# A change to a kernel

A Trainium2 kernel in raw Bass. Each change is traced through the code before it is run; then its result is given, and at the end why.

## The inputs

From the reference program:

~~~python
D_MODEL = 1024
BATCH = 1
SEQ = 256
DEPTH = 1
CHUNK = 64
N_META = 16
N_HEADS = 8
HEAD_DIM = 64
V_HEAD_DIM = 2 * HEAD_DIM
ATT_QK = N_HEADS * 2 * HEAD_DIM
ATT_V = N_HEADS * V_HEAD_DIM
CONV_CH = D_MODEL
CONV_K = 31
D_FF = 2816
FFN_CONV_K = 3
QB = 128
NEG_INF = -1e30
IN_COLS = 2 * ATT_QK + ATT_V + 2 * CONV_CH + 2 * D_MODEL
N_MEM = 256
EPS = 1e-6
NEG = -1e30
A_HEADS = 16
A_HEAD_DIM = 64
A_WIDTH = A_HEADS * A_HEAD_DIM
MOBA_BLOCK = 256
MOBA_TOPK = 3
MOBA_Q_CHUNK = 32
ROPE_THETA = 10000.0
B_HEADS = 8
B_KEY_DIM = 128
B_VAL_DIM = D_MODEL // B_HEADS
B_KEY_WIDTH = B_HEADS * B_KEY_DIM
B_VAL_WIDTH = B_HEADS * B_VAL_DIM
HGRN_CHUNK = 64
X_HEADS = 4
X_HEAD_DIM = D_MODEL // X_HEADS
FFN_HIDDEN = ((8 * D_MODEL + 3 * 256 - 1) // (3 * 256)) * 256
IN_WIDTHS = (A_WIDTH, A_WIDTH, A_WIDTH, B_KEY_WIDTH, B_KEY_WIDTH, B_VAL_WIDTH, B_VAL_WIDTH, D_MODEL, D_MODEL)
IN_WIDTH = A_WIDTH * 3 + B_KEY_WIDTH * 2 + B_VAL_WIDTH * 2 + D_MODEL * 2
def setup_inputs(seed=0):
    out = dict(first_inputs(seed))
    for name, value in second_inputs(seed + 1).items():
        if name != "x":
            out[name + "_2"] = value
    return out
def setup_inputs(seed=0):
    import zlib
    import numpy as np
    out = dict(_drawn_inputs(seed))
    spreads = {}
    factors = {'lambda_k1': 3.355,
     'lambda_q2': 3.542,
     'conv_dw_b': 3.691,
     'conv_ln_b': 6.857,
     'ffn_dw_b': 3.499,
     'norm_mix_g_2': 5.071,
     'hgrn_lb_logits_2': 3.103,
     'hgrn_norm_g_2': 8.0,
     'norm_x_g_2': 8.0,
     'norm_mem_g_2': 8.0,
     'norm_ffn_g_2': 16.42,
     'final_norm_g_2': 7.768}
    for name, (base, spread) in spreads.items():
        noise = np.random.default_rng([zlib.crc32(name.encode()), seed]).standard_normal(out[name].shape)
        drawn = base * np.exp(spread * noise) if base else spread * noise
        out[name] = __import__('jax').numpy.asarray(drawn.astype(out[name].dtype))
    for name, factor in factors.items():
        out[name] = (out[name] * factor).astype(out[name].dtype)
    return out
~~~

## The kernel

This version passes the check below. Parts that the changes do not touch are left out, as marked.

~~~python
from contextlib import ExitStack
import concourse.bass as bass
from concourse import mybir
F32 = mybir.dt.float32
F32R = mybir.dt.float32r
I32 = mybir.dt.int32
ALU = mybir.AluOpType
ACT = mybir.ActivationFunctionType
AX = mybir.AxisListType.X
P = 128
D = 1024
KB = D // P
SEQ = 256
META = 16
T1 = META + SEQ
LEAD = 2
Q0 = META - LEAD
TQ = T1 - Q0
# ... lines 19 to 21 left out
TAPS = 31
# ... lines 23 to 29 left out
LEVELS = (64, 32, 16, 8, 4, 2, 1)
RING = 8
KEY_SCALE = 0.5 * P ** -0.5
# ... lines 33 to 40 stand in the diff
    ("norm_mix_g_2", KB), ("lb_logits", 2 * KB), ("hgrn_norm_g_2", KB), ("norm_x_g_2", KB), ("norm_mem_g_2", KB),
    ("norm_ffn_g_2", KB), ("final_norm_g_2", KB), ("lambdas", 4 * HD), ("ones", P), ("ident", P), ("rotate", P),
    ("inv_freq", 1), ("eps6", 1), ("eps5", 1), ("causal", P), ("level_masks", len(LEVELS) * P),
# ... lines 44 to 50 left out
PHASES = [
    ("heads1", 4, (0, 1, 2, 3, 0, 1, 2, 3), (2,) * 8),
# ... lines 53 to 71 left out
SPLIT = ("heads1", "mem_v", "up1", "up1_end", "down1", "down1_end", "forget", "heads2", "mix_out2", "cross_q", "up2", "up2_end", "down2", "down2_end")
# ... lines 73 to 76 left out
BANKS = {"heads1": (0, 1, 2) * 5 + (1,), "mem_v": (0, 1, 2, 0, 1, 2, 0, 1), "heads2": (0, 1) * 8}
CONV_BANK = 3
DOWN_BANK = 4
class Stream:
    def __init__(self):
        self.at, self.split_at, split = {}, {}, 0
        chunk, done, landed, used = 0, 0, [0] * RING, [0] * 4
        for name, iters, slots, tiles in PHASES:
# ... lines 85 to 87 left out
            elif name.endswith("end"):
# ... lines 89 to 137 left out
class Tally:
    def __init__(self, engine):
        self.engine, self.base, self.inside, self.i, self.body = engine, {}, {}, None, {}
    def before(self, sem, k=1):
        v = self.now(sem)
        (self.base if self.i is None else self.inside)[sem.name] = \
            (self.base if self.i is None else self.inside).get(sem.name, 0 if self.i is not None else credit(sem.name)) + k
        return v
    def next(self, sem, k=1):
        self.before(sem, k)
        return self.now(sem)
    def now(self, sem, but=0):
        v = self.base.get(sem.name, credit(sem.name)) - but
        if self.i is not None:
            v = self.i * self.body.get(sem.name, 0) + (v + self.inside.get(sem.name, 0))
        return v
    def enter(self, loop, i):
        self.i, self.loop, self.inside = i, loop, {}
        self.body = BODY.get((self.engine, loop), {})
    def leave(self, iters):
        check_body(self.engine, self.loop, self.inside, self.body)
        for name, k in self.inside.items():
            self.base[name] = self.base.get(name, credit(name)) + iters * k
        self.i = None
def check_body(engine, loop, found, stated):
    assert found == stated, (engine, loop, found)
def hold(eng, sem, value):
    if not (isinstance(value, int) and value <= 0):
        eng.wait_ge(sem, value)
def blocks_kernel(nc, a):
    ctx = ExitStack()
    with ctx:
# ... lines 170 to 179 left out
        res = sb("res", [P, KB, T1])
        res2 = sb("res2", [P, KB, SEQ])
        xT = sb("xT", [P, KB, T1])
        sq = sb("sq", [P, KB, T1])
        k_mem = sb("k_mem", [P, KB, SEQ])
# ... lines 185 to 191 left out
        root = sb("root", [P, T1])
        rinv = sb("rinv", [P, T1])
        small = sb("small", [P, 96])
        parts = rounded("parts", [P, RING - HIGH, KB * CW], "ring", HIGH * KB * CW)
        x_high = rounded("x_high", [P, KB, T1], "xT")
        x_low = rounded("x_low", [P, KB, TQ], "glu")
        act_high = rounded("act_high", [P, FT, SEQ], "act")
        act_low = rounded("act_low", [P, FT, TQ], "branch")
        x_low1 = rounded("x_low1", [P, KB, T1], "act", KB * SEQ)
        x_low2 = rounded("x_low2", [P, KB, SEQ], "ring", X_SLOT * KB * CW)
        mem_high = rounded("mem_high", [P, KB, SEQ], "act")
        mem_low = rounded("mem_low", [P, KB, SEQ], "res2")
        cross_high = rounded("cross_high", [P, KB, SEQ], "act")
        cross_low = rounded("cross_low", [P, KB, SEQ], "act", KB * SEQ)
        ps = ctx.enter_context(nc.psum_tensor("ps", [P, 8, 512], F32))
# ... lines 207 to 216 left out
        def col(name, j=0, n=1):
            return table[:, AT[name] + j:AT[name] + j + n] if isinstance(j, int) else \
                table[:, bass.ds(j + AT[name], n)]
        ones, ident = col("ones", 0, P), col("ident", 0, P)
# ... lines 221 to 238 left out
        mem = carve(actf, 0, KB, SEQ)
# ... lines 240 to 281 left out
        neg_lam, lam_t, sub_w, spare = small[:, 8:9], small[:, 10:14], small[:, 14:15], small[:, 15:16]
# ... lines 283 to 285 left out
        table_in, res_in, mem_in, pos_in, out_sent = (sem(n) for n in ("table_in", "res_in", "mem_in", "pos_in", "out_sent"))
# ... lines 287 to 289 left out
        bank_full = {b: sem(f"bank_full{b}") for b in range(2, 8)}
        bank_read = {b: sem(f"bank_read{b}") for b in range(2, 8)}
        dve_step, act_step, pool_step = sem("dve_step"), sem("act_step"), sem("pool_step")
        consts_ready = sem("consts_ready")
        squared, rooted, normed = sem("squared"), sem("rooted"), sem("normed")
        added, summed = sem("added"), sem("summed")
# ... lines 296 to 304 left out
        forget_ready, log_ready, cum_ready, lb_exp = sem("forget_ready"), sem("log_ready"), sem("cum_ready"), sem("lb_exp")
# ... lines 306 to 309 left out
        x_high_ready, x_low_ready, hidden_high, hidden_low = (sem(n) for n in ("x_high_ready", "x_low_ready", "hidden_high", "hidden_low"))
# ... lines 311 to 325 left out
        def _(sp):
            for k in range(0, KB, 2):
                sp.dma_start(res[:, k:k + 2, :], a["h_in"][:, k:k + 2, :]).then_inc(res_in, 16)
            for s in [*tile_read, *bank_full.values(), *bank_read.values(), probs_ready, level_ready, decay_ready, conv_ready, *act_ready]:
                sp.sem_inc(s, 1)
            last = [[] for _ in range(RING)]
            def load(phase, i, c, free):
                first, _, _, _, _, slots, _, _ = STREAM.at[phase]
                for sem_, value in free:
                    sp.wait_ge(sem_, value)
                sp.dma_start(ring[:, slots[c], :], a["weights"][i * len(slots) + (first + c)]).then_inc(landed[slots[c]], 16)
            def used(phase, i, c):
# ... lines 338 to 346 stand in the diff
                        for c in range(len(slots)):
                            earlier = [e for e in range(c) if slots[e] == slots[c]]
                            later = [e for e in range(len(slots)) if slots[e] == slots[c]]
                            load(phase, i, c, used(phase, i, earlier[-1]) if earlier else used(phase, i - 1, later[-1]))
# ... lines 351 to 361 left out
            sp.wait_ge(normed, NORMS["out"] * KB + KB)
            sp.dma_start(a["out"], xT[:, :, 0:SEQ]).then_inc(out_sent, 16)
            sp.wait_ge(out_sent, 16)
        @block.tensor
        def _(pe):
            n = Tally("tensor")
            def tile(phase, i, t, moving, width, ready=None):
# ... lines 369 to 373 left out
                for k in range(KB):
                    if ready is not None and t == 0:
# ... lines 376 to 379 left out
            def by_token(phase, i, t, first, src, extra=None):
# ... lines 381 to 385 left out
                if extra:
                    for k in range(KB):
                        pe.matmul(ps[0:extra, b, CW:2 * CW], src(k, 0, extra), ring[:, slot, k * CW:(k + 1) * CW],
                                  start=k == 0, stop=k == KB - 1)
                for k in range(KB):
                    mm = pe.matmul(ps[:, b, 0:CW], src(k, first, P), ring[:, slot, k * CW:(k + 1) * CW],
                                   start=k == 0, stop=k == KB - 1)
                mm.then_inc(tile_done, 1)
            def channel_sum(bank, src, width, ready, order=tuple(range(KB))):
                hold(pe, bank_read[bank], n.now(bank_read[bank]))
                for k in order:
# ... lines 397 to 409 stand in the diff
            def weight_parts(phase, c):
                p = STREAM.parity(phase, c)
                return parts[:, p, :], parts[:, LOW - HIGH + p, :]
# ... lines 413 to 423 left out
            def split_tile(phase, i, t, high_x, low_x, width, first_token=0):
# ... lines 425 to 427 left out
                x = lambda part: lambda k: part[:, k, first_token:first_token + width]
# ... lines 429 to 434 left out
            def split_by_token(phase, i, t, first_token, high_x, low_x, extra=False):
# ... lines 436 to 441 left out
                for start_token, at in ([(0, CW)] if extra else []) + [(first_token, 0)]:
# ... lines 443 to 446 left out
            def split_raw(phase, which, high_x, low_x, width):
                high, low = weight_parts(phase, 0)
                banks = [STREAM.bank(phase, e) for e in range(2)]
                def products(w, x, ks, ready=None, begin=False, end=False):
                    for k in ks:
                        if ready:
                            pe.wait_ge(ready, INPUTS[which] * KB + k + 1)
                        for e in range(2):
                            mm = pe.matmul(ps[:, banks[e], 0:width], w[:, k * CW + e * P:k * CW + e * P + P],
                                           x[:, k, 0:width], start=begin and k == 0, stop=end)
                            if end:
# ... lines 458 to 462 left out
                products(high, high_x, early, x_high_ready, begin=True)
                products(high, low_x, early, x_low_ready)
                norm_sum_of_two(width, which)
                wait_low(phase, 0, 0)
                products(low, high_x, early)
# ... lines 468 to 474 stand in the diff
                    for k in range(KB):
                        if ready:
# ... lines 477 to 483 stand in the diff
                    pe.wait_ge(split_high, STREAM.split(phase, i, c) * 2)
                    for e in range(2):
                        hold(pe, tile_read[banks[e]], STREAM.before(phase, i, 2 * c + e))
                    products((0, 1), high, x_high, begin=True, ready=x_high_ready)
                    wait_low(phase, i, c)
                    products((0, 1), low, x_high)
                    products((0, 1), high, x_low, end=True, ready=x_low_ready)
                    return
# ... lines 492 to 499 stand in the diff
                hold(pe, bank_read[4], n.before(bank_read[4]))
                for m in range(2):
                    mm = pe.matmul(ps[:, 4 + m, 0:width], qT[HD * m:HD * m + HD, h, LEAD + P * i:LEAD + P * i + P],
# ... lines 503 to 511 left out
            def values1(u):
                h = u // 2
                hold(pe, bank_read[6], n.now(bank_read[6]))
                hold(pe, bank_read[7], n.before(bank_read[7]))
                pe.matmul(ps[:, 7, 0:P], v_meta[0:META, h * P:h * P + P], a1M[0:META, :], start=True, stop=False)
                for j in range(u % 2 + 1):
# ... lines 518 to 526 stand in the diff
                    elif t in (4, 5):
                        split_by_token("heads1", i, t, META + P * (t % 2), x_high, x_low1, extra=t == 5)
                    elif t < 10:
                        split_tile("heads1", i, t, x_high, x_low1, T1)
# ... lines 531 to 538 stand in the diff
                    proj(6 + 2 * u)
                    proj(7 + 2 * u)
                    if u >= 1:
# ... lines 542 to 545 left out
                proj(13)
                values1(2)
                turn1(3)
# ... lines 549 to 555 stand in the diff
                    hold(pe, bank_read[4], n.now(bank_read[4]))
                mm = pe.matmul(ps[0:LEAD, 4 + m, h * META:(h + 1) * META], qM[HD * m:HD * m + HD, h, :],
                               kM[HD * m:HD * m + HD, h, :], start=True, stop=True)
            mm.then_inc(bank_full[4], 1)
            def mem_v(t):
                split_by_token("mem_v", 0, t, P * (t % 2), mem_high, mem_low)
# ... lines 562 to 566 left out
            hold(pe, bank_read[6], n.now(bank_read[6]))
# ... lines 568 to 577 left out
            def head_sums(src, width, ready, first=None):
                for b in range(4, 8):
                    hold(pe, bank_read[b], n.before(bank_read[b]))
                    pe.wait_ge(ready, n.next(ready) if first is None else first + b - 3)
                    pe.matmul(ps[:, b, 0:width], ones, src(b - 4), start=True, stop=True).then_inc(bank_full[b], 1)
            pe.wait_ge(conv_ready, 1 + KB)
            channel_sum(CONV_BANK, conv, TQ, conv_ready)
            mem_v(5)
            att_first = n.before(squared, HEADS)
            head_sums(lambda j: sq[:, j, 0:TQ], TQ, squared, att_first)
            pe.wait_ge(centered, KB)
            channel_sum(CONV_BANK, xT, TQ, squared)
            n.before(bank_read[CONV_BANK])
            mem_v(6)
            head_sums(lambda j: sq[:, 4 + j, 0:TQ], TQ, squared, att_first + 4)
            mem_v(7)
            for t in range(8):
                tile("conv_out", 0, t, lambda k: conv[:, k, :], TQ, ready=(conv_act, 1))
            for t in range(8):
                tile("mix_out1", 0, t, lambda k: xT[:, k, 0:TQ], TQ, ready=(mixed, 1))
            norm_sum_of_two(TQ, "ffn1")
            def ffn(up, down, width, count):
                if up == "up1":
                    split_chunk(up, 0, 0, width, first=INPUTS["ffn1"] * KB)
                else:
                    split_raw(up, "ffn2", x_high, x_low, width)
                for c in range(1, 4):
                    split_chunk(up, 0, c, width)
                with pe.Fori(1, 5) as i:
                    for c in range(4):
                        split_chunk(up, i, c, width)
                for c in range(2):
                    split_chunk(up + "_end", 0, c, width)
                def chunk(phase, i, c, first, last):
# ... lines 612 to 783 left out
            def values_x(h):
                hold(pe, bank_read[5], n.now(bank_read[5]))
# ... lines 786 to 792 left out
            for h in range(4):
                if h == 0:
                    split_raw("cross_q", "cross", cross_high, cross_low, SEQ)
                else:
                    split_chunk("cross_q", 0, h, SEQ, x_high=cross_high, x_low=cross_low)
# ... lines 798 to 807 left out
            hold(pe, bank_read[6], n.now(bank_read[6]))
# ... lines 809 to 812 left out
        def _(sc):
            n = Tally("scalar")
            def act_fn(out, src, fn, sem_, **kw):
                ins = sc.activation(out, src, fn, **kw)
                ins.then_inc(sem_, 1)
                n.before(sem_)
                return ins
            def copy_tile(phase, i, t, out, src, scale=1.0, fn=ACT.Copy):
                b = STREAM.bank(phase, t)
                sc.wait_ge(tile_done, STREAM.done(phase, i, t))
                sc.activation(out, src, fn, scale=scale).then_inc(tile_read[b], 1)
            def root_of_mean(bank, width, count, eps, out, sem_):
                sc.wait_ge(bank_full[bank], n.next(bank_full[bank]))
                sc.activation(out, ps[:, bank, 0:width], ACT.Sqrt, bias=col(eps), scale=1.0 / count).then_inc(sem_, 1)
            def high_parts(phase, i, c, free):
                slot, p = STREAM.at[phase][5][c % len(STREAM.at[phase][5])], STREAM.parity(phase, c)
                sc.wait_ge(landed[slot], STREAM.landed(phase, i, c))
                if free is not None:
                    sc.wait_ge(tile_done, free)
                for half in (1, 0):
                    cols = slice(half * HALF_CHUNK, (half + 1) * HALF_CHUNK)
                    sc.activation(parts[:, p, cols], ring[:, slot, cols], ACT.Copy).then_inc(split_high, 1)
            def x_high_parts(dst, src, width, first):
                for k in range(KB):
                    sc.wait_ge(normed, first + k + 1)
                    sc.activation(dst[:, k, 0:width], src[:, k, 0:width], ACT.Copy).then_inc(x_high_ready, 1)
# ... lines 839 to 861 stand in the diff
                hold(sc, probs_ready, n.before(probs_ready))
                for m in range(2):
                    ins = sc.activation(ps[:, 4 + m, 0:width], ps[:, 4 + m, 0:width], ACT.Exp, bias=nmax[:, m:m + 1],
                                        accum_out=rsum[:, m:m + 1])
                ins.then_inc(bank_read[4], 1)
            def turned1(u):
                sc.wait_ge(bank_full[6], n.next(bank_full[6]))
                hold(sc, bank_full[7], n.now(bank_full[7]))
                sc.activation(a1M[0:META, :], ps[0:META, 6, 2 * P:3 * P], ACT.Copy)
                sc.activation(a1T[:, 0:P * (u % 2 + 1)], ps[:, 6, 0:P * (u % 2 + 1)], ACT.Copy).then_inc(bank_read[6], 1)
            def output1(i, u):
                h = u // 2
# ... lines 874 to 881 stand in the diff
                    bk = STREAM.bank("heads1", t)
                    sc.wait_ge(tile_done, STREAM.done("heads1", i, t))
                    sc.activation(out, ps[:, bk, 0:out.shape[-1]], ACT.Tanh, scale=0.5).then_inc(tile_read[bk], 1)
                hold(sc, bank_full[4], n.before(bank_full[4], 4))
# ... lines 886 to 891 stand in the diff
                hold(sc, bank_full[7], n.now(bank_full[7]))
                copy_tile("heads1", i, 4, vN[:, 0, :], ps[:, STREAM.bank("heads1", 4), 0:CW])
                for t in range(4):
                    sc.wait_ge(tile_read[STREAM.bank("heads1", t)], STREAM.before("heads1", i, t) + 1)
                sc.activation(qM[:, bass.ds(i * 2, 2), :], qT[:, :, 0:LEAD], ACT.Copy)
                sc.activation(kM[:, bass.ds(i * 2, 2), :], kT[:, :, 0:META], ACT.Copy)
                sc.wait_ge(tile_done, STREAM.done("heads1", i, 5))
                bk = STREAM.bank("heads1", 5)
# ... lines 900 to 905 stand in the diff
                tanh1(6, tanh_b[:, 0, :])
                tanh1(7, tanh_b[:, 1, :])
                ahead1(3)
# ... lines 909 to 914 stand in the diff
                tanh1(10, gates[:, i * 2, :])
                tanh1(11, gates[:, i * 2 + 1, :])
                ahead1(5)
# ... lines 918 to 923 left out
                output1(i, 2)
                turned1(3)
                copy_tile("heads1", i, 14, k_mem[:, i * 2, :], ps[:, STREAM.bank("heads1", 14), 0:SEQ])
# ... lines 927 to 933 stand in the diff
            load_table(ACT.Sqrt)
            def mem_v(t):
                copy_tile("mem_v", 0, t, v_mem[:, t % 2, t // 2 * CW:(t // 2 + 1) * CW],
                          ps[:, STREAM.bank("mem_v", t), 0:CW])
                if t in (1, 3):
                    high_parts("mem_v", 0, t // 2 + 2, STREAM.done("mem_v", 0, t))
# ... lines 940 to 951 left out
            for h in range(HEADS):
                act_fn(sq[:, h, 0:TQ], att[:, h, :], ACT.Square, squared)
# ... lines 954 to 957 left out
            for k in range(KB):
                sc.wait_ge(centered, k + 1)
                act_fn(xT[:, k, 0:TQ], conv[:, k, :], ACT.Square, squared)
            for j in range(4):
                root_of_mean(4 + j, TQ, P, "eps6", att_root[:, 0, j * TQ:(j + 1) * TQ], bank_read[4 + j])
            root_of_mean(CONV_BANK, TQ, D, "eps5", root[:, 0:TQ], bank_read[CONV_BANK])
            mem_v(6)
            for j in range(4):
                root_of_mean(4 + j, TQ, P, "eps6", att_root[:, 1, j * TQ:(j + 1) * TQ], bank_read[4 + j])
            for k in range(KB):
# ... lines 968 to 970 left out
                sc.activation(conv[:, k, :], conv[:, k, :], ACT.Silu, scale=col("conv_ln_w", k),
                              bias=col("conv_ln_b", k)).then_inc(conv_act, 1)
            def down_high(down, between=None):
                free = [STREAM.done(down, d // 4, d % 4) for d in range(8)] + [STREAM.done(down + "_end", 0, 0)]
                for d in range(9):
                    if d + 2 < 8:
                        high_parts(down, (d + 2) // 4, (d + 2) % 4, free[d])
                    else:
                        high_parts(down + "_end", 0, d + 2 - 8, free[d])
                    if between and d == 2:
                        between()
            def squares_of_sum(phase, src, then=None, raw=None, weight=None):
                load_table(ACT.Sqrt)
                for t in range(KB + 1):
                    for name, c, at, _ in splits_between(phase, then):
                        if t == at:
                            high_parts(name, 0, c, STREAM.done(phase, 0, t - 1))
                    if t < KB:
                        b = STREAM.bank(phase, t)
                        sc.wait_ge(tile_read[b], STREAM.before(phase, 0, t) + 1)
                        act_fn(sq[:, t, 0:src(t).shape[-1]], src(t), ACT.Square, squared)
                        if raw is not None:
                            sc.activation(raw[:, t, 0:SEQ], src(t), ACT.Copy, scale=col(weight, t)).then_inc(x_high_ready, 1)
            squares_of_sum("mix_out1", lambda t: res[:, t, Q0:T1], "up1")
            root_of_mean(4, TQ, D, "eps6", root[:, 0:TQ], rooted)
            x_high_parts(x_high, sq, TQ, NORMS["ffn1"] * KB)
# ... lines 997 to 1034 left out
            def tables2():
# ... lines 1036 to 1038 left out
                sc.wait_ge(consts_ready, 2)
                sc.activation(lb_t[:, 0:16], lb_t[:, 0:16], ACT.Exp).then_inc(lb_exp, 1)
# ... lines 1041 to 1044 left out
            for k in range(KB):
                sc.wait_ge(normed, NORMS["final1"] * KB + k + 1)
# ... lines 1047 to 1061 left out
            def decay(x):
                sc.wait_ge(diff_ready, n.next(diff_ready))
                reuse(x)
                sc.activation(el[:, x % 2, :], dl[:, x % 2, :], ACT.Exp).then_inc(decay_ready, 1)
            def cross_decay(i, h):
# ... lines 1067 to 1069 left out
                sc.activation(cross_e[:, 1, :], bh[:, P:SEQ], ACT.Exp).then_inc(decay_ready, 1)
# ... lines 1071 to 1082 left out
            def output2(i, s):
                sc.wait_ge(bank_full[6], n.now(bank_full[6]))
# ... lines 1085 to 1160 left out
            for g in range(2):
                for j in range(4):
                    root_of_mean(4 + j, SEQ, P, "eps6", head_root[:, g, j * SEQ:(j + 1) * SEQ], bank_read[4 + j])
            for sem_ in split_low:
                sc.wait_ge(sem_, STREAM.split("heads2", 3, 9))
            for t in range(KB):
                if t in (4, 6):
                    high_parts("mix_out2", 0, t // 2 - 2, STREAM.done("branch_b", 0, t - 1))
                sc.wait_ge(mixed, KB + t + 1)
                sc.activation(x_high[:, t, 0:SEQ], sq[:, t, 0:SEQ], ACT.Copy).then_inc(x_high_ready, 1)
            squares_of_sum("mix_out2", lambda t: res2[:, t, :], "cross_q", cross_high, "norm_x_g_2")
            root_of_mean(4, SEQ, D, "eps6", root[:, 0:SEQ], rooted)
            def exps_x(h):
                sc.wait_ge(max_ready, n.next(max_ready))
                for blk in range(2):
                    ins = sc.activation(pX[:, blk, :], ps[:, 4, blk * SEQ:(blk + 1) * SEQ], ACT.Exp,
                                        bias=nmax[:, blk:blk + 1], accum_out=rsum[:, blk:blk + 1])
                ins.then_inc(bank_read[4], 1)
            def turned_x(h):
                sc.wait_ge(bank_full[5], n.next(bank_full[5]))
                hold(sc, bank_full[6], n.now(bank_full[6]))
# ... lines 1182 to 1186 left out
            def query_x(h):
                high_parts("cross_q", 0, h + 2, STREAM.done("cross_q", 0, 2 * h + 1))
# ... lines 1189 to 1203 left out
            squares_of_sum("cross_out", lambda t: res2[:, t, :], "up2", x_high, "norm_ffn_g_2")
            root_of_mean(4, SEQ, D, "eps6", root[:, 0:SEQ], rooted)
            def gates2(phase, i, g):
                for x in range(2):
# ... lines 1208 to 1210 left out
                    act_fn(silu_g[:, 2 * (g % 2) + x, :], taps[:, 2 * (g % 2) + x, :], ACT.Silu, gate_act)
                for c in range(2):
                    ahead(phase, i, 2 * g + c, "up2")
            with sc.Fori(0, 5) as i:
                n.enter("up2", i)
                gates2("up2", i, 0)
                gates2("up2", i, 1)
                n.leave(5)
# ... lines 1219 to 1221 left out
            root_of_mean(4, SEQ, D, "eps6", root[:, 0:SEQ], rooted)
        @block.vector
        def _(ve):
            n = Tally("vector")
# ... lines 1226 to 1237 stand in the diff
                    ve.tensor_tensor(dst[:, k, 0:width], src[:, k, 0:width], high[:, k, 0:width].bitcast(F32), ALU.subtract)\
# ... lines 1239 to 1245 stand in the diff
            step(ve.tensor_tensor(lam[:, 2 * HD:3 * HD], lam[:, 2 * HD:3 * HD], lam[:, 3 * HD:4 * HD], ALU.mult))
            step(ve.reduce_sum(lam_t[:, 0:1], lam[:, 0:HD], AX))
            ve.reduce_sum(lam_t[:, 1:2], lam[:, 2 * HD:3 * HD], AX).then_inc(consts_ready, 1)
# ... lines 1249 to 1256 stand in the diff
            def maxima1(u):
                width = META + P * (u % 2 + 1)
                ve.wait_ge(bank_full[4], n.next(bank_full[4]))
                step(ve.memset(ps[0:CHUNK, 4:6, width - CHUNK:width], NEG))
                ve.tensor_reduce(nmax, ps[:, 4:6, 0:width], AX, ALU.max, negate=True).then_inc(max_ready, 1)
            def combine1(u):
                width = META + P * (u % 2 + 1)
                ve.wait_ge(bank_read[4], n.next(bank_read[4]))
                step(ve.reciprocal(rden, rsum))
# ... lines 1266 to 1268 left out
                ve.scalar_tensor_tensor(a1[:, 0:width], ps[:, 5, 0:width], coef[:, 0:1], a1[:, 0:width],
                                        ALU.mult, ALU.add).then_inc(probs_ready, 1)
            def glu1(i, h):
                b, g = STREAM.bank("heads1", 8 + h), STREAM.bank("heads1", 6 + h)
                ve.wait_ge(tile_read[g], STREAM.before("heads1", i, 6 + h) + 1)
                ve.wait_ge(tile_done, STREAM.done("heads1", i, 8 + h))
                ve.scalar_tensor_tensor(glu[:, i * 2 + h, TAPS - 1:TAPS - 1 + T1], tanh_b[:, h, :], 1.0,
                                        ps[:, b, 0:T1], ALU.add, ALU.mult).then_inc(tile_read[b], 1)
            def pair(j):
                return slice(j, j + 2) if isinstance(j, int) else bass.ds(j, 2)
            def conv_lead(j):
                w = col("conv_dw_w", j * TAPS, 2 * TAPS).rearrange("p (t k) -> p t k", k=TAPS)
                for l in range(LEAD):
                    ins = ve.tensor_tensor(lead_t[:, l, :, :], glu[:, pair(j), Q0 + l:Q0 + l + TAPS], w, ALU.mult)
                step(ins)
                step(ve.reduce_sum(lead_s, lead_t.rearrange("p l t k -> p t l k"), AX))
                bias = col("conv_dw_b", j, 2)
                step(ve.tensor_tensor(conv[:, pair(j), 0:LEAD], lead_s, spread(bias, LEAD), ALU.add))
            def conv_taps(j, first, end):
                for k in range(first, end):
                    for h in range(2):
                        w = col("conv_dw_w", (j + h) * TAPS + k)
                        u = glu[:, j + h, META + k:META + k + SEQ]
                        acc = ps[:, CONV_BANK, h * SEQ:(h + 1) * SEQ]
                        if k == 0:
                            hold(ve, conv_ready, n.now(conv_ready))
                            ve.tensor_scalar(acc, u, w, col("conv_dw_b", j + h), ALU.mult, ALU.add)\
                              .then_inc(dve_step, 1)
                            n.before(dve_step)
                        elif k < TAPS - 1:
                            ve.wait_ge(dve_step, n.now(dve_step, 1))
                            ve.scalar_tensor_tensor(acc, u, w, acc, ALU.mult, ALU.add).then_inc(dve_step, 1)
                            n.before(dve_step)
                        else:
                            ve.wait_ge(dve_step, n.now(dve_step, 1 - h))
                            ve.scalar_tensor_tensor(conv[:, j + h, LEAD:TQ], u, w, acc, ALU.mult, ALU.add)\
                              .then_inc(conv_ready, 1)
                if end == TAPS:
                    n.before(conv_ready, 2)
            def pair1(i, earlier):
                if earlier is not None:
                    conv_taps(earlier, 13, 25)
                maxima1(0)
# ... lines 1312 to 1317 stand in the diff
                if earlier is not None:
                    conv_taps(earlier, 29, TAPS)
                combine1(1)
# ... lines 1321 to 1323 left out
                ve.wait_ge(tile_read[STREAM.bank("heads1", 9)], STREAM.before("heads1", i, 9) + 1)
                conv_lead(i * 2)
                combine1(2)
                conv_taps(i * 2, 0, 4)
                maxima1(3)
# ... lines 1329 to 1335 stand in the diff
                pair1(i + 1, i * 2)
                n.leave(3)
            ve.wait_ge(bank_full[4], n.next(bank_full[4]))
# ... lines 1339 to 1347 left out
            step(ve.reciprocal(m_sum, m_sum))
            step(ve.tensor_tensor(sM[0:LEAD, :, :], sM[0:LEAD, :, :], spread(m_sum, META), ALU.mult))
            ve.scalar_tensor_tensor(aM[0:LEAD, :, :], sM[0:LEAD, HEADS:, :], neg_lam[0:LEAD, :], sM[0:LEAD, 0:HEADS, :],
                                    ALU.mult, ALU.add).then_inc(meta_probs, 1)
# ... lines 1352 to 1354 left out
            for k in range(KB):
                ve.scalar_tensor_tensor(conv[:, k, :], ps[:, CONV_BANK, 0:TQ], -1.0 / D, conv[:, k, :], ALU.mult, ALU.add)\
                  .then_inc(centered, 1)
            def gate_heads(g):
                heads = att[:, 4 * g:4 * g + 4, :].rearrange("p h t -> p (h t)")
                r_g = att_root[:, g, :]
                step(ve.reciprocal(r_g, r_g))
                step(ve.scalar_tensor_tensor(heads, heads, sub_w, r_g, ALU.mult, ALU.mult))
                ve.scalar_tensor_tensor(heads, gates[:, 4 * g:4 * g + 4, :].rearrange("p h t -> p (h t)"), 1.0, heads,
                                        ALU.add, ALU.mult).then_inc(att_gated, 1)
            n.next(bank_full[CONV_BANK])
            ve.wait_ge(bank_read[CONV_BANK], n.next(bank_read[CONV_BANK]))
            step(ve.reciprocal(rinv[:, 0:TQ], root[:, 0:TQ]))
            for k in range(KB):
                ve.tensor_tensor(conv[:, k, :], conv[:, k, :], rinv[:, 0:TQ], ALU.mult).then_inc(conv_scaled, 1)
            ve.wait_ge(bank_read[7], 1 + 4 * 4 + 1 + 1)
            gate_heads(0)
            for t in range(KB):
# ... lines 1373 to 1378 left out
                ve.scalar_tensor_tensor(xT[:, t, 0:TQ], gates[:, KB + t, :], 1.0, ps[:, b, 0:TQ], ALU.add, ALU.mult)\
                  .then_inc(tile_read[b], 1)
                ve.wait_ge(tile_read[b], STREAM.before("conv_out", 0, t) + 1)
                ve.tensor_tensor(xT[:, t, 0:TQ], xT[:, t, 0:TQ], att[:, t, :], ALU.add).then_inc(mixed, 1)
            def add_tiles(phase, dst, width, then=None, raw=None, low=None, weight=None, which=None):
                def low_raw(t):
                    ve.wait_ge(x_high_ready, INPUTS[which] * KB + t + 1)
                    ve.scalar_tensor_tensor(low[:, t, 0:SEQ], dst(t), col(weight, t), raw[:, t, 0:SEQ].bitcast(F32),
                                            ALU.mult, ALU.subtract).then_inc(x_low_ready, 1)
                for t in range(KB + 1):
                    if raw is not None and t == KB:
# ... lines 1390 to 1393 left out
                    if t < KB:
                        b = STREAM.bank(phase, t)
                        ve.wait_ge(tile_done, STREAM.done(phase, 0, t))
                        ve.scalar_tensor_tensor(dst(t), ps[:, b, 0:width], HALF[phase], dst(t), ALU.mult, ALU.add)\
                          .then_inc(tile_read[b], 1)
                    if raw is not None and 0 < t < KB:
                        low_raw(t - 1)
            def inverse_root(width, roots):
                ve.wait_ge(rooted, roots)
# ... lines 1403 to 1452 left out
            def tables1():
# ... lines 1454 to 1469 left out
                ve.tensor_tensor(lb_t[:, 8:16], l1, lb_t[:, 16:24], ALU.subtract).then_inc(consts_ready, 1)
                ve.wait_ge(lb_exp, 2)
# ... lines 1472 to 1493 left out
            with ve.Fori(0, HEADS) as i:
                n.enter("cumulate", i)
                for half in range(2):
                    part = bT[:, i, half * P:half * P + P]
                    ins = ve.tensor_tensor_scan(part, ones, part, 0.0, ALU.mult, ALU.add)
                ins.then_inc(cum_ready, 1)
                n.leave(HEADS)
            masks = col("level_masks", 0, len(LEVELS) * P).bitcast(I32).rearrange("p (l c) -> p l c", c=P)
# ... lines 1502 to 1516 left out
            def place(l, bank, at, sem_):
                m = LEVELS[l]
                ve.sem_inc(place_waited, 1)
                ins = ve.copy_predicated(halves(diag, m)[:, :, 1, :], masks[:, l, :].rearrange("p (b m) -> p b m", m=m),
                                         ps[:, bank, at:at + P].rearrange("p (b m) -> p b m", m=m))
                ins.then_inc(sem_, 1)
                ve.wait_ge(sem_, n.next(sem_))
            def gather0():
                hold(ve, bank_full[3], n.now(bank_full[3]))
# ... lines 1526 to 1540 left out
            def rope2(x, bank):
# ... lines 1542 to 1545 left out
                ve.tensor_tensor(x, x, rope_t, ALU.add).then_inc(bank_read[bank], 1)
            def maxima2(j):
                ve.wait_ge(bank_full[4], n.next(bank_full[4]))
                blocks = ps[:, 4, 0:4 * P].rearrange("p (a b) -> p a b", b=P)[:, 0:3:2, :]
                step(ve.tensor_tensor(blocks, blocks, col("causal", 0, P).rearrange("p (o b) -> p o b", o=1).to_broadcast([P, 2, P]),
                                      ALU.add))
                ve.tensor_reduce(nmax[:, 0:1], ps[:, 4, 0:P], AX, ALU.max, negate=True).then_inc(max_ready, 1)
                ve.tensor_reduce(nmax[:, 1:2], ps[:, 4, P:3 * P], AX, ALU.max, negate=True).then_inc(max_ready, 1)
            def normalise2():
                ve.wait_ge(bank_read[4], n.next(bank_read[4]))
                step(ve.reciprocal(rden, rsum))
                ve.tensor_scalar(p2[:, 0:P], p2[:, 0:P], rden[:, 0:1], None, ALU.mult)
                ve.tensor_scalar(p2[:, P:3 * P], p2[:, P:3 * P], rden[:, 1:2], None, ALU.mult).then_inc(probs_ready, 1)
            def silu2(i, t, x, tanh, out):
                b = STREAM.bank("heads2", t)
# ... lines 1561 to 1567 stand in the diff
            with ve.Fori(0, 4) as i:
                n.enter("heads2", i)
                hold(ve, bank_full[7], n.now(bank_full[7]))
# ... lines 1571 to 1613 left out
                n.leave(4)
            def gate_a(ts):
                for t in ts:
                    b = STREAM.bank("branch_a", t)
                    ve.wait_ge(tile_done, STREAM.done("branch_a", 0, t))
                    ve.scalar_tensor_tensor(xT[:, t, 0:SEQ], gates[:, t, 0:SEQ], 1.0, ps[:, b, 0:SEQ], ALU.add, ALU.mult)\
                      .then_inc(tile_read[b], 1)
            gate_a(range(4))
            for g in range(2):
# ... lines 1623 to 1625 left out
                step(ve.reciprocal(head_root[:, g, :], head_root[:, g, :]))
# ... lines 1627 to 1631 left out
            def low_mixed(t):
                ve.wait_ge(x_high_ready, INPUTS["mixed2"] * KB + t + 1)
                ve.tensor_tensor(x_low[:, t, 0:SEQ], sq[:, t, 0:SEQ], x_high[:, t, 0:SEQ].bitcast(F32), ALU.subtract)\
                  .then_inc(x_low_ready, 1)
            for t in range(KB):
# ... lines 1637 to 1641 left out
                ve.tensor_tensor(sq[:, t, 0:SEQ], xT[:, t, 0:SEQ], branch_t[:, t % 2, :], ALU.add).then_inc(mixed, 1)
# ... lines 1643 to 1701 left out
        def _(gp):
# ... lines 1703 to 1705 left out
            def add_squares(which, first, end, width):
                for k in range(first, end):
                    gp.wait_ge(squared, SQUARES[which] * KB + k + 1)
                    if k > 1:
                        gp.wait_ge(added, n.now(added))
                    ins = gp.tensor_tensor(sq[:, 0, 0:width], sq[:, 0, 0:width], sq[:, k, 0:width], ALU.add)
                    if k < KB - 2:
                        ins.then_inc(added, 1)
                        n.before(added)
                    else:
                        ins.then_inc(summed, 1)
# ... lines 1717 to 1871 left out
~~~

## The check

Each version is built for the chip and then run in the instruction-level simulator with its race detector on. The run must end, and the outputs must be finite and agree with the reference within bounds. A version can fail by a data race, a semaphore race, a deadlock, NaN or inf, wrong values, a read of memory that it has not written, or a refusal by the build. The simulator fills memory that was never written with NaN and refuses most reads of bytes that still belong to an earlier tile.

## Change 1, to the kernel above

~~~diff
--- before.py
+++ after.py
@@ -33,8 +33,8 @@
 LOG_MIN = 2.0 ** -63
 NORMS = {"mix1": 0, "mem": 1, "ffn1": 2, "final1": 3, "mix2": 4, "out": 5}
 CW = 2 * P
-SQUARES = {"ffn1": 4, "cross": 8, "ffn2": 9}
-SUMS = {"ffn1": 1, "cross": 2, "ffn2": 3}
+SQUARES = {"mix1": 0, "mem": 1, "ffn1": 4, "cross": 8, "ffn2": 9}
+SUMS = {"mix1": 1, "mem": 2, "ffn1": 3, "cross": 4, "ffn2": 5}
 TABLE = [
     ("norm_mix_w", KB), ("subln_w", 1), ("conv_dw_w", KB * TAPS), ("conv_dw_b", KB), ("conv_ln_w", KB),
     ("conv_ln_b", KB), ("norm_ffn_w", KB), ("ffn_dw_w", 2 * FT * 3), ("ffn_dw_b", 2 * FT), ("norm_final_w", KB),
@@ -338,9 +338,13 @@
                 if phase in SPLIT:
                     return [(split_low[0], STREAM.split(phase, i, c)), (split_low[1], STREAM.split(phase, i, c))]
                 return [(tile_done, STREAM.done(phase, i, sum(STREAM.at[phase][6][:c + 1]) - 1))]
+            sp.wait_ge(res_in, 64)
+            sp.wait_ge(table_in, 16)
             for phase, iters, slots, tiles in PHASES:
                 for c in range(len(slots)):
                     load(phase, 0, c, last[slots[c]])
+                    if phase == "heads1" and c == 3:
+                        sp.dma_start(mem[:, :, :], a["mem"]).then_inc(mem_in, 16)
                     last[slots[c]] = used(phase, 0, c)
                 if iters > 1:
                     with sp.Fori(1, iters) as i:
@@ -397,13 +401,14 @@
                     pe.wait_ge(ready, n.next(ready))
                     mm = pe.matmul(ps[:, bank, 0:width], ones, src[:, k, 0:width], start=k == order[0], stop=k == order[-1])
                 mm.then_inc(bank_full[bank], 1)
-            def norm_sum_of_two(width, which):
+            def norm_sum_of_two(width, which, src=sq, bank=4):
                 hold(pe, rooted, n.before(rooted))
-                hold(pe, bank_read[4], n.now(bank_read[4]))
+                hold(pe, bank_read[bank], n.now(bank_read[bank]))
                 pe.wait_ge(summed, SUMS[which])
-                pe.matmul(ps[:, 4, 0:width], ones, sq[:, 0, 0:width], start=True, stop=False)
+                pe.matmul(ps[:, bank, 0:width], ones, src[:, 0, 0:width], start=True, stop=False)
                 pe.wait_ge(squared, n.next(squared, KB))
-                pe.matmul(ps[:, 4, 0:width], ones, sq[:, KB - 1, 0:width], start=False, stop=True).then_inc(bank_full[4], 1)
+                pe.matmul(ps[:, bank, 0:width], ones, src[:, KB - 1, 0:width], start=False, stop=True)\
+                  .then_inc(bank_full[bank], 1)
             def norm_sum(width, src=sq):
                 hold(pe, rooted, n.before(rooted))
                 channel_sum(4, src, width, squared)
@@ -468,7 +473,7 @@
                 products(high, high_x, last, x_high_ready)
                 products(low, high_x, last)
                 products(high, low_x, last, x_low_ready, end=True)
-            def split_chunk(phase, i, c, width, first=None, x_low=x_low, x_high=x_high):
+            def split_chunk(phase, i, c, width, first=None, x_low=x_low, x_high=x_high, first_token=0):
                 high, low = weight_parts(phase, c)
                 banks = [STREAM.bank(phase, 2 * c + e) for e in range(2)]
                 def products(es, w, x, begin=False, end=False, ready=None):
@@ -477,7 +482,8 @@
                             pe.wait_ge(ready, first + k + 1)
                         for e in es:
                             mm = pe.matmul(ps[:, banks[e], 0:width], w[:, k * CW + e * P:k * CW + e * P + P],
-                                           x[:, k, 0:width], start=begin and k == 0, stop=end and k == KB - 1)
+                                           x[:, k, first_token:first_token + width], start=begin and k == 0,
+                                           stop=end and k == KB - 1)
                             if end and k == KB - 1:
                                 mm.then_inc(tile_done, 1)
                 if first is not None:
@@ -492,8 +498,7 @@
                 for e in range(2):
                     split_tile(phase, i, 2 * c + e, x_high, x_low, width)
             pe.wait_ge(table_in, 16)
-            norm_sum(T1)
-            norm_sum(SEQ, k_mem)
+            norm_sum_of_two(T1, "mix1")
             def scores1(u):
                 h, i = u // 2, u % 2
                 width = META + P * (i + 1)
@@ -518,9 +523,7 @@
                     mm = pe.matmul(ps[:, 7, 0:P], vN[:, j, h * P:h * P + P], a1T[:, j * P:j * P + P],
                                    start=False, stop=j == u % 2)
                 mm.then_inc(bank_full[7], 1)
-            pe.wait_ge(x_low_ready, KB)
-            with pe.Fori(0, 4) as i:
-                n.enter("heads1", i)
+            def heads1(i, start=False):
                 def proj(t):
                     if t in (0, 1, 10, 11, 12, 13):
                         split_tile("heads1", i, t, x_high, x_low1, TQ, Q0)
@@ -531,8 +534,12 @@
                     else:
                         pe.wait_ge(x_low_ready, 2 * KB)
                         split_tile("heads1", i, t, mem_high, mem_low, SEQ)
-                for t in range(6):
+                if start:
+                    split_chunk("heads1", 0, 0, TQ, first=0, x_low=x_low1, first_token=Q0)
+                for t in range(2 * start, 6):
                     proj(t)
+                if start:
+                    norm_sum_of_two(SEQ, "mem", k_mem, 7)
                 pe.wait_ge(kv_ready, n.next(kv_ready))
                 scores1(0)
                 for u in range(3):
@@ -549,7 +556,11 @@
                 proj(14)
                 values1(3)
                 proj(15)
-                n.leave(4)
+            heads1(0, True)
+            with pe.Fori(0, 3) as i:
+                n.enter("heads1", i)
+                heads1(i + 1)
+                n.leave(3)
             for j in range(2 * HEADS):
                 m, h = j // HEADS, j % HEADS
                 if j == 0:
@@ -839,23 +850,15 @@
             def load_table(fn):
                 sc.activation(spare, col("eps6"), fn)
             sc.dma_start(table[:, :], a["table"]).then_inc(table_in, 16)
-            sc.dma_start(mem[:, :, :], a["mem"]).then_inc(mem_in, 16)
             sc.wait_ge(table_in, 16)
             load_table(ACT.Sqrt)
             sc.wait_ge(res_in, 64)
             for k in range(KB):
                 act_fn(sq[:, k, :], res[:, k, :], ACT.Square, squared)
             root_of_mean(4, T1, D, "eps6", root[:, :], rooted)
-            sc.wait_ge(mem_in, 16)
-            for k in range(KB):
-                act_fn(k_mem[:, k, :], mem[:, k, :], ACT.Square, squared)
+            high_parts("heads1", 0, 0, None)
             x_high_parts(x_high, sq, T1, NORMS["mix1"] * KB)
-            high_parts("heads1", 0, 0, None)
             high_parts("heads1", 0, 1, None)
-            root_of_mean(4, SEQ, D, "eps6", root[:, 0:SEQ], rooted)
-            x_high_parts(mem_high, k_mem, SEQ, NORMS["mem"] * KB)
-            sc.wait_ge(consts_ready, 1)
-            sc.activation(lam_t[:, 2:4], lam_t[:, 0:2], ACT.Exp).then_inc(lb_exp, 1)
             def exps1(u):
                 width = META + P * (u % 2 + 1)
                 sc.wait_ge(max_ready, n.next(max_ready))
@@ -874,8 +877,7 @@
                 sc.wait_ge(bank_full[7], n.next(bank_full[7]))
                 sc.activation(att[:, i * 2 + h, LEAD + P * (u % 2):LEAD + P * (u % 2) + P], ps[:, 7, 0:P],
                               ACT.Copy).then_inc(bank_read[7], 1)
-            with sc.Fori(0, 4) as i:
-                n.enter("heads1", i)
+            def heads1(i, start=False):
                 def ahead1(c):
                     high_parts("heads1", i, c + 2, STREAM.done("heads1", i, 2 * c + 1))
                 def tanh1(t, out):
@@ -886,6 +888,10 @@
                 for t in (0, 1):
                     copy_tile("heads1", i, t, qT[:, t, :], ps[:, STREAM.bank("heads1", t), 0:TQ], HD ** -0.5)
                 ahead1(0)
+                if start:
+                    sc.wait_ge(mem_in, 16)
+                    for k in range(KB):
+                        act_fn(k_mem[:, k, :], mem[:, k, :], ACT.Square, squared)
                 for t in (2, 3):
                     copy_tile("heads1", i, t, kT[:, t - 2, :], ps[:, STREAM.bank("heads1", t), 0:T1])
                 ahead1(1)
@@ -900,6 +906,10 @@
                 sc.activation(vM[0:META, bass.ds(i * CW, CW)], ps[0:META, bk, CW:2 * CW], ACT.Copy)
                 sc.activation(v_meta[0:META, :], ps[0:META, bk, CW:2 * CW], ACT.Copy).then_inc(kv_ready, 1)
                 sc.activation(vN[:, 1, :], ps[:, bk, 0:CW], ACT.Copy).then_inc(tile_read[bk], 1)
+                if start:
+                    root_of_mean(7, SEQ, D, "eps6", root[:, 0:SEQ], rooted)
+                    sc.wait_ge(consts_ready, 1)
+                    sc.activation(lam_t[:, 2:4], lam_t[:, 0:2], ACT.Exp).then_inc(lb_exp, 1)
                 ahead1(2)
                 exps1(0)
                 hold(sc, tile_read[STREAM.bank("heads1", 9)], STREAM.before("heads1", i, 6))
@@ -909,6 +919,8 @@
                 turned1(0)
                 exps1(1)
                 ahead1(4)
+                if start:
+                    x_high_parts(mem_high, k_mem, SEQ, NORMS["mem"] * KB)
                 output1(i, 0)
                 turned1(1)
                 exps1(2)
@@ -927,7 +939,11 @@
                 output1(i, 3)
                 copy_tile("heads1", i, 15, k_mem[:, i * 2 + 1, :], ps[:, STREAM.bank("heads1", 15), 0:SEQ])
                 ahead1(7)
-                n.leave(4)
+            heads1(0, True)
+            with sc.Fori(0, 3) as i:
+                n.enter("heads1", i)
+                heads1(i + 1)
+                n.leave(3)
             sc.dma_start(pos_i, a["positions"]).then_inc(pos_in, 16)
             sc.wait_ge(meta_shift, 2)
             sc.activation(sM[0:LEAD, :, :], sM[0:LEAD, :, :], ACT.Exp).then_inc(meta_exp, 1)
@@ -1226,12 +1242,20 @@
             def step(ins):
                 ins.then_inc(dve_step, 1)
                 ve.wait_ge(dve_step, n.next(dve_step))
-            def norm(width, src, dst, weight, roots):
+            def norm(width, src, dst, weight, roots, inverse=rinv):
                 ve.wait_ge(rooted, roots)
-                step(ve.reciprocal(rinv[:, 0:width], root[:, 0:width]))
+                step(ve.reciprocal(inverse[:, 0:width], root[:, 0:width]))
                 for k in range(KB):
-                    ve.scalar_tensor_tensor(dst(k), src(k), col(weight, k), rinv[:, 0:width], ALU.mult, ALU.mult)\
+                    ve.scalar_tensor_tensor(dst(k), src(k), col(weight, k), inverse[:, 0:width], ALU.mult, ALU.mult)\
                       .then_inc(normed, 1)
+            def add_squares(which, src, width):
+                for k in range(1, KB - 1):
+                    ve.wait_ge(squared, SQUARES[which] * KB + k + 1)
+                    ins = ve.tensor_tensor(src[:, 0, 0:width], src[:, 0, 0:width], src[:, k, 0:width], ALU.add)
+                    if k < KB - 2:
+                        step(ins)
+                    else:
+                        ins.then_inc(summed, 1)
             def x_low_parts(dst, src, high, width, name):
                 for k in range(KB):
                     ve.wait_ge(x_high_ready, INPUTS[name] * KB + k + 1)
@@ -1239,7 +1263,8 @@
                       .then_inc(x_low_ready, 1)
             ve.wait_ge(table_in, 16)
             ve.memset(glu[:, :, 0:TAPS - 1], 0.0)
-            norm(T1, lambda k: res[:, k, :], lambda k: sq[:, k, :], "norm_mix_w", 1)
+            add_squares("mix1", sq, T1)
+            norm(T1, lambda k: res[:, k, :], lambda k: sq[:, k, :], "norm_mix_w", 1, ps[:, 5, :])
             x_low_parts(x_low1, sq, x_high, T1, "mix1")
             lam = col("lambdas", 0, 4 * HD)
             step(ve.tensor_tensor(lam[:, 0:HD], lam[:, 0:HD], lam[:, HD:2 * HD], ALU.mult))
@@ -1249,8 +1274,7 @@
             cw = col("conv_dw_w", 0, KB * TAPS)
             step(ve.tensor_scalar(cw, cw, 0.5, None, ALU.mult))
             step(ve.tensor_scalar(sub_w, col("subln_w"), 1.0 - LAMBDA_INIT, None, ALU.mult))
-            norm(SEQ, lambda k: mem[:, k, :], lambda k: k_mem[:, k, :], "norm_mem_g_2", 2)
-            x_low_parts(mem_low, k_mem, mem_high, SEQ, "mem")
+            add_squares("mem", k_mem, SEQ)
             ve.wait_ge(lb_exp, 1)
             step(ve.tensor_tensor(neg_lam, lam_t[:, 3:4], lam_t[:, 2:3], ALU.subtract))
             step(ve.tensor_scalar(neg_lam, neg_lam, -LAMBDA_INIT, None, ALU.add))
@@ -1312,6 +1336,9 @@
                 if earlier is not None:
                     conv_taps(earlier, 25, 27)
                 combine1(0)
+                if earlier is None:
+                    norm(SEQ, lambda k: mem[:, k, :], lambda k: k_mem[:, k, :], "norm_mem_g_2", 2)
+                    x_low_parts(mem_low, k_mem, mem_high, SEQ, "mem")
                 if earlier is not None:
                     conv_taps(earlier, 27, 29)
                 maxima1(1)
@@ -1329,7 +1356,7 @@
                 conv_taps(i * 2, 4, 6)
                 combine1(3)
                 conv_taps(i * 2, 6, 13)
-            n.next(bank_full[4], 2)
+            n.next(bank_full[4])
             pair1(0, None)
             with ve.Fori(0, 3) as i:
                 n.enter("heads1", i)
@@ -1561,7 +1588,7 @@
                 ve.wait_ge(tanh_ready, n.next(tanh_ready))
                 ve.scalar_tensor_tensor(out, tanh, 1.0, ps[:, b, 0:SEQ], ALU.add, ALU.mult).then_inc(tile_read[b], 1)
             n.next(bank_full[4], 3)
-            n.next(bank_full[7], 4 * 4 + 3)
+            n.next(bank_full[7], 4 * 4 + 4)
             n.next(bank_read[4], 2)
             n.next(bank_read[7], 4 * 4 + 3)
             ve.wait_ge(rope_ready, 2)
~~~

### Trace

Step 1, the hunks in order.
- SQUARES and SUMS gain "mix1" and "mem"; the SUMS entries for ffn1, cross and ffn2 become 3, 4 and 5.
- SP waits for `res_in` and `table_in` before the weights, and loads `mem` after chunk 3 of heads1.
- PE: `norm_sum_of_two` takes `src` and `bank`. `split_chunk` takes `first_token`. The two `norm_sum` calls become one "mix1" sum in bank 4 and one "mem" sum in bank 7.
- PE: heads1 is peeled, iteration 0 with `start`, then `Fori(0, 3)`.
- ScalarE: the mem DMA, mem squares, mem root, `lb_exp` and mem high parts move into peeled heads1(0).
- VectorE: `norm` takes `inverse` (`ps[:, 5, :]` for mix1). A new `add_squares` raises `summed`. The mem norm and its low parts move into `pair1(0, None)`. Tally constants for `bank_full[4]` and `bank_full[7]` change.

Step 2, the mix1 sum. VectorE waits `squared` at k+1, from 2 to 7, adding sq[1..6] into sq[0]. The first five adds pass through `step`, and k=6 raises `summed` to 1. PE waits `summed` 1, multiplies sq[0], waits `squared` 8 and multiplies sq[7] with stop. The norm overwrites sq only after `rooted` 1, which follows the bank 4 read, which follows both matmuls. The sum is complete and ordered.

Step 3, is bank 5 legal as the inverse? `reciprocal` writes fp32, which VectorE may write to PSUM. Each `scalar_tensor_tensor` reads res from SBUF and one PSUM tensor, within the Trainium skill's PSUM limit of one such tensor input; the weight column is a pointer scalar. The reciprocal goes through `step`, so its result is visible. PE first writes bank 5 in scores1(0), after `kv_ready`. That needs tile 5, whose chunks need `x_low_ready`, raised by VectorE after the norm. No access to bank 5 overlaps.

Step 4, the first chunk. `split_chunk("heads1", 0, 0, TQ, first=0, ..., first_token=Q0)` waits `x_high_ready` k+1 and `x_low_ready` k+1. ScalarE's `high_parts("heads1", 0, 0, None)` comes before `x_high_parts`, and `mix1` low parts follow on VectorE. Columns 14 to 271 lie inside T1 = 272. Tiles 0 and 1 finish at k=7 in that order, as `tile_done` expects.

Step 5, mem and its buffers. `mem` and `mem_high` share act offset 0, and `x_low1` begins at KB*SEQ, beyond them. SP issues the DMA and ScalarE waits `mem_in` 16 before squaring. `mem_high[k]` is written after `normed` 8+k+1, by which time mem[k] was read. Tile 14 of iteration 0 overwrites k_mem[0] only after `x_low_ready` 2*KB, so the low parts have read it.

Step 6, the mem sum. VectorE waits `squared` 10 to 15 and raises `summed` to 2. PE, after proj(5), waits `rooted` 1, `summed` 2 and `squared` 16. ScalarE raises those squares after `ahead1(0)`, needing only tiles 0 and 1. ScalarE then drains tiles 2 to 5 before `root_of_mean(7, ...)`, so PE can reach the sum. The root write comes after VectorE's earlier read of root, through `summed` 2. `lb_exp` is raised after that, and VectorE waits for it after `add_squares("mem", ...)`; this chain has no cycle.

Step 7, the bank 7 reader raises `rooted`, not `bank_read[7]`. Does values1(0) overwrite bank 7 too early? values1 waits `bank_read[6]` from turned1(0), which stands after root_of_mean on ScalarE. The strict FIFO queue and completion increment order that read before the write.

Step 8, counts. VectorE now skips one `bank_full[4]` event, since only mix1 uses bank 4. Its `bank_full[7]` total gains one for mem. The tensor and scalar tallies put one body into base and then leave(3), so loop totals remain four bodies. `summed` 3 for ffn1 follows the two VectorE increments.

Step 9, the moved mem norm inside `pair1(0, None)`. VectorE order for the peeled pair is:
- `maxima1(0)`, raising `max_ready` to 1;
- `combine1(0)`;
- `norm(SEQ, ..., "norm_mem_g_2", 2)`, raising `normed` from 8 to 16;
- `x_low_parts(mem_low, k_mem, mem_high, SEQ, "mem")`, waiting `x_high_ready` at INPUTS["mem"]*KB + k + 1;
- `maxima1(1)`, raising `max_ready` to 2.

The INPUTS line is left out. The heads1 tiles for mem wait `x_low_ready` 2*KB, so mem is input 1, and the first wait is 9.

ScalarE order for the same stretch is:
- `exps1(0)`, waiting `max_ready` 1;
- `tanh1(6, ...)`, `tanh1(7, ...)`, `ahead1(3)`;
- `turned1(0)`;
- `exps1(1)`, whose first instruction is `sc.wait_ge(max_ready, n.next(max_ready))`, value 2;
- `ahead1(4)`;
- `x_high_parts(mem_high, k_mem, SEQ, ...)`, the increments 9 to 16 of `x_high_ready`.

Can VectorE pass its wait? `x_high_ready` stands at 8 after mix1. Other visible increments are in `squares_of_sum` and later ScalarE code, all behind `exps1(1)`. Can ScalarE pass its wait? `max_ready` is raised once per `maxima1`, and the SP credit list does not name it. The second raise is `maxima1(1)`, behind `x_low_parts` on VectorE. So VectorE waits for an increment behind ScalarE's wait, and ScalarE waits for one behind VectorE's. Each queue is in order, so neither moves.

Step 10, can PE break it? PE raises neither semaphore. Scores1(1) and turn1(0) may finish, but they only fill banks. GpSimd's omitted lines have no visible role in mem's high parts. The cycle is present on every schedule.

Step 11, the remaining place. In the peeled call `bass.ds(i * 2, 2)` gets the integer 0; the helper is offered as ordinary slicing, so this is a small doubt about the build.

Step 12, weighing. Sums, aliases, bank 7 and the tallies hold. The cycle between `x_low_parts("mem")` before `maxima1(1)` and `exps1(1)` before `x_high_parts(mem_high, ...)` is certain and falls in the first head pair. The forecast is a deadlock there, before any output is formed.

Verdict before the run: it deadlocks (chance of passing: 3 in 100).

### Result

The version deadlocked.

~~~text
DeadlockException: Deadlock detected!
simulate(): machine quiescent with 19 timeline(s) still parked — deadlock:
  core 0 I-10957: parked on SemWait { wait: SyncWait { sync_type: semaphore, id: 170, ant_name: Some("split_high"), wait_mode: sem_ge_reg, wait_value: None, wait_reg: Some("Pool_tmp_10954") }, receive_overhead_ns: 35 }
  core 0 I-142: parked on SemWait { wait: SyncWait { sync_type: semaphore, id: 171, ant_name: Some("split_low0"), wait_mode: sem_ge_reg, wait_value: None, wait_reg: Some("SP_tmp_139") }, receive_overhead_ns: 0 }
  core 0 I-6414: parked on SemWait { wait: SyncWait { sync_type: semaphore, id: 139, ant_name: Some("max_ready"), wait_mode: sem_ge_imm, wait_value: Some(2), wait_reg: None }, receive_overhead_ns: 4 }
  core 0 I-8092: parked on SemWait { wait: SyncWait { sync_type: semaphore, id: 173, ant_name: Some("x_high_ready"), wait_mode: sem_ge_imm, wait_value: Some(9), wait_reg: None }, receive_overhead_ns: 7 }
[cut]
~~~

## Trying a fix

Step 9 found this fault: the wait for `max_ready` 2 (I-6414) is ScalarE's in `exps1(1)`, and the wait for `x_high_ready` 9 (I-8092) is VectorE's in `x_low_parts` for "mem". The peeled ScalarE call has to raise 9 to 16 before `exps1(1)`.

~~~diff
--- before.py
+++ after.py
@@ -918,8 +918,8 @@
                 ahead1(3)
                 turned1(0)
+                if start:
+                    x_high_parts(mem_high, k_mem, SEQ, NORMS["mem"] * KB)
                 exps1(1)
                 ahead1(4)
-                if start:
-                    x_high_parts(mem_high, k_mem, SEQ, NORMS["mem"] * KB)
                 output1(i, 0)
                 turned1(1)
~~~

ScalarE then waits only for `normed` 9 to 16, which VectorE raises after `combine1(0)` and `rooted` 2, both fed by earlier ScalarE work. `x_low_parts` can finish, `maxima1(1)` follows and `exps1(1)` passes. No count or buffer changes. The risk is a second fault that the deadlock hid: an alias of `rinv` or `root` in a left-out line, or a tally after heads1. A pass is likely. Chance of passing: 82 in 100.

The patched version passed the check.

The pass confirms that the order of the mem high parts against `exps1(1)` was the fault, and that `rinv`, `root` and the later tallies hid no second one; the patched version was not run on a chip. The patch cures the cycle and keeps every other part of the change. In the peeled call alone, `exps1(1)` and `ahead1(4)` now come after the mem high parts.

## Why change 1 failed

The rule is that work behind an unmet wait on an engine's queue cannot raise what that wait needs; it rests on the Trainium skill's strict FIFO for ScalarE and VectorE. Before the change, both engines finished the whole mem exchange ahead of the first `maxima1` and `exps1`, so the two handshakes could not cross. On a chip the same waits would be unsatisfiable, which the skill lists as a cause of hangs; this was not run.

The trace in hindsight. The forecast was right, and step 9 decided it and holds. Step 1 is wrong to list the mem DMA among the ScalarE work that moves into the peeled call: the diff takes that DMA from ScalarE's queue and gives it to SP, as the SP entry of the same step says, and only the wait for `mem_in` stands in the peeled call. It inferred input index 1 for mem because the INPUTS line is left out; the wait value in the message supports it. Step 7's wait on `bank_read[6]` is printed in `values1`, but the code of `turn1` is left out, and step 10 rested on left-out GpSimd lines. The deadlock confirms that nothing there broke the cycle, and the patched version's pass found no fault at bank 7. Step 11's doubt about `bass.ds` with integer 0 is settled, since the program was built and simulated.

To carry over. When a norm or split is moved into the middle of another pipeline's per-unit sequence, list each engine's waits and increments in program order. Follow each wait to the increment that meets it, and from there to the waits ahead of that increment on its own engine's queue, through as many engines as it takes; the chain must never come back to the wait where it began. A wait ahead of a needed increment does no harm if it can be met without that increment.
